# A change to a kernel

A Trainium2 kernel in Tile. Each change is traced through the code before it is run; then its result is given, and at the end why.

## The inputs

From the reference program:

~~~python
D_MODEL = 1024
BATCH = 1
SEQ = 256
DEPTH = 1
D_MIX = D_MODEL
HEAD_DIM = 64
SB_HEADS = 8
SB_WIDTH = SB_HEADS * HEAD_DIM
SG_HEADS = 8
SG_WIDTH = SG_HEADS * HEAD_DIM
D_IN = 3 * SB_WIDTH + 2 * SG_WIDTH
CHUNK = 128
Q_BLOCK = 128
N_GROUPS = 4
EXPERTS_PER_GROUP = 8
TOP_K = 2
D_EXPERT = 512
EPS = 1e-6
DA_HEADS = 4
DA_DIM = 64
NSA_HEADS = 8
NSA_GROUPS = 2
NSA_DIM = 64
NSA_CMP_BLOCK = 32
NSA_SEL_BLOCK = 64
NSA_TOPN = 16
NSA_WINDOW = 512
NSA_CMP_HIDDEN = 256
MEM_LEN = 256
CA_HEADS = 4
CA_DIM = 128
PEER_HEADS = 8
PEER_NKEYS = 128
PEER_EXPERTS = PEER_NKEYS * PEER_NKEYS
PEER_DKEY = 256
PEER_TOPK = 16
PEER_CHUNK = 128
DA_QK = DA_HEADS * 2 * DA_DIM
DA_V = DA_HEADS * 2 * DA_DIM
NSA_Q = NSA_HEADS * NSA_DIM
NSA_KV = 6 * NSA_GROUPS * NSA_DIM
NSA_G = NSA_HEADS * 3
IN_SIZES = (DA_QK, DA_QK, DA_V, NSA_Q, NSA_KV, NSA_G, D_MODEL, D_MODEL)
IN_TOTAL = DA_QK * 2 + DA_V + NSA_Q + NSA_KV + NSA_G + 2 * D_MODEL
_drawn_inputs = setup_inputs
def setup_inputs(seed=0):
    out = dict(first_inputs(seed))
    for name, value in second_inputs(seed + 1).items():
        if name != "x":
            out[name + "_2"] = value
    return out
def setup_inputs(seed=0):
    import zlib
    import numpy as np
    out = dict(_drawn_inputs(seed))
    spreads = {}
    factors = {'sg_norm_g': 4.612,
     'b_spatial': 3.265,
     'sb_out_norm_g': 3.105,
     'sg_out_norm_g': 3.976,
     'ffn_norm_g': 2.678,
     'b_router_group': 4.22,
     'b_router_expert': 4.327,
     'norm_mix_2': 4.17,
     'diff_subln_2': 5.756,
     'nsa_cmp_pos_2': 3.514,
     'nsa_ck_w1_2': 2.689,
     'nsa_ck_w2_2': 2.679,
     'norm_cross_2': 8.0,
     'norm_mem_2': 8.0,
     'norm_ffn_2': 45.961,
     'norm_final_2': 8.027}
    for name, (base, spread) in spreads.items():
        noise = np.random.default_rng([zlib.crc32(name.encode()), seed]).standard_normal(out[name].shape)
        drawn = base * np.exp(spread * noise) if base else spread * noise
        out[name] = __import__('jax').numpy.asarray(drawn.astype(out[name].dtype))
    for name, factor in factors.items():
        out[name] = (out[name] * factor).astype(out[name].dtype)
    return out
~~~

## The kernel

This version passes the check below. Parts that the changes do not touch are left out, as marked.

~~~python
import math
import numpy as np
import concourse.bass as bass
import concourse.tile as tile
import concourse.bacc as _bacc
from concourse import mybir
from concourse.bass import ds
from concourse.masks import make_identity
F32 = mybir.dt.float32
F32R = mybir.dt.float32r
BF16 = mybir.dt.bfloat16
I32 = mybir.dt.int32
# ... lines 13 to 15 left out
AX = mybir.AxisListType
PSUM = bass.MemoryType.PSUM
D = 1024
T = 256
EPS = 1e-6
CAP = 64
N_ACT0 = 3
NEG = -1e30
# ... lines 24 to 29 stand in the diff
        self.tc, self.nc, self.I, self.out, self.dbg, self.ctx = tc, tc.nc, I, out, dbg or {}, ctx
# ... lines 31 to 37 stand in the diff
        return f"{s}_{self.cnt}"
    def const(self, shape, name, dt=F32):
        return self.cp.tile(shape, dt, tag=name, name=name)
    def keep(self, shape, name, dt=F32):
        return self.cst.tile(shape, dt, tag=name, name=name)
    def tmp(self, shape, tag, bufs=2, dt=F32):
        return self.tp.tile(shape, dt, tag=tag, name=self.nm(tag), bufs=bufs)
    def acc(self):
        return self.psp.tile([128, 512], F32, tag="acc", name=self.nm("acc"), bufs=2)
    def oacc(self):
        return self.psp.tile([128, 512], F32, tag="oa", name=self.nm("oa"), bufs=2)
    def wk(self):
        return self.psp.tile([128, 512], F32, tag="wk", name=self.nm("wk"), bufs=4)
    def act(self, dt=F32):
        return self.ap_.tile([128, 2048], dt, tag="act", name=self.nm("act"), bufs=self.n_act)
    def queue(self, *srcs, pool=None):
        self.todo += [(x, pool) for x in srcs]
        self.n_first = sum(p != "own" for _, p in self.todo) if pool == "own" else 10 ** 6
        self.fill()
    def fill(self):
        while self.todo:
# ... lines 59 to 65 stand in the diff
                if self.n_first <= self.n_w:
                    pool = "sp"
                elif not room[pool]:
# ... lines 69 to 86 stand in the diff
                    self.after(load, x)
                self.before = [load]
            self.ahead.append((t, pool))
    def next_w(self, n=None):
        r = []
        for _ in range(n or 1):
            self.fill()
            r.append(self.ahead.pop(0)[0])
        return r if n else r[0]
    def split(self, src, gp=None):
# ... lines 97 to 100 left out
        hi = self.hl.tile([128, 1024], F32R, tag="hi", name=self.nm("hi"), bufs=self.n_hi)
        lo = self.hl.tile([128, 1024], F32R, tag="lo", name=self.nm("lo"), bufs=self.n_lo)
        if len(src.shape) == 3:
            hi, lo = [z.rearrange("p (k c) -> p k c", k=src.shape[1]) for z in (hi, lo)]
# ... lines 105 to 112 left out
        mm(ps, lhsT=a[0], rhs=b[1], start=False, stop=False)
        return first, mm(ps, lhsT=a[1], rhs=b[0], start=False, stop=stop)
# ... lines 115 to 117 left out
        r = self.cst.tile([128, 8], F32, tag="rs_" + tag, name=self.nm("rs"), bufs=2)[:, :n]
# ... lines 119 to 126 left out
    def small(self, n, tag, bufs=2, dt=F32):
        return self.tp.tile([128, n], dt, tag=tag, name=self.nm(tag), bufs=bufs)
# ... lines 129 to 135 left out
                out = self.hl.tile([128, 1024], F32R, tag="hi", name=self.nm("junk"), bufs=self.n_hi)
# ... lines 137 to 142 left out
        d = _f(self.hl.tile([128, 1024], F32R, tag="lo", name=self.nm("diag"), bufs=self.n_lo))[:, :256]
        for j in range(2):
            nc.vector.tensor_scalar(d[:, j * 128:(j + 1) * 128], self.ident, rs[:, j:j + 1], None, op0=ALU.mult)
        ps = self.wk()[:, :256]
        nc.tensor.matmul(ps, lhsT=self.ones, rhs=d, start=True, stop=True)
# ... lines 148 to 152 left out
    def xpair(self, rows, gain):
        hi, lo = self.pair_tiles()
# ... lines 155 to 158 left out
    def flip(self, rows, hi, lo, g):
        nc = self.nc
        pt = self.wk()[:, :256]
# ... lines 162 to 174 left out
    def dense_T(self, wt, x, evac=None, gp=None, ps=None):
        ps = (ps or self.acc)().rearrange("p (n t) -> p n t", n=2)
        for n in range(2):
            hi, lo = wt[n] if isinstance(wt, list) else self.part_T(wt, n, gp)
# ... lines 179 to 183 left out
    def dense_R(self, wt, x, evac=None, gp=None):
        ps = self.acc().rearrange("p (j c) -> p j c", j=2)
        w = wt if isinstance(wt, list) else [self.part_R(wt, kh, gp) for kh in range(2)]
        w = [[z.rearrange("p (k c) -> p k c", k=4) for z in p] for p in w]
        for k in range(8):
            hi, lo = w[k // 4]
# ... lines 190 to 196 left out
    def half_R(self, wt, ch, o, evac):
        hi, lo = self.half(wt, ch)
        ps = self.acc().rearrange("p (j c) -> p j c", j=2)
# ... lines 200 to 204 left out
    def add_scaled(self, i, rs):
        def evac(ps):
            for j in range(2):
                X = self.X[:, j, i * 256:(i + 1) * 256]
                self.nc.vector.scalar_tensor_tensor(X, ps[:, j, :], rs[:, j:j + 1], X, op0=ALU.mult, op1=ALU.add)
        return evac
    def add_x(self, i):
        X = self.X[:, :, i * 256:(i + 1) * 256]
        return lambda ps: self.nc.vector.tensor_tensor(X, X, ps, op=ALU.add)
    def after(self, a, b):
        a, b = [getattr(z, "ins", z) for z in (a, b)]
        self.tc.add_manual_dep(a, b.name, mybir.DependencyInfo(
            mybir.DependencyClass.NoSync, mybir.DependencyReason.DATA), reason="order on one engine")
# ... lines 218 to 223 left out
        self.ident = c([128, 128], "ident")
# ... lines 225 to 229 left out
        self.iota = c([128, 128], "iota")
        nc.gpsimd.iota(self.iota, pattern=[[1, 128]], base=0, channel_multiplier=0,
                       allow_small_or_imprecise_dtypes=True)
# ... lines 233 to 239 left out
    def phase_a(self):
        nc, I = self.nc, self.I
# ... lines 242 to 250 left out
        X = self.X
# ... lines 252 to 288 left out
        rs = self.rstd(ss, 2, D, "x")
# ... lines 290 to 334 left out
        live = {}
        def scores(h):
            n, po = h // 2, 64 * (h % 2)
            kh, qh = kT[po:po + 64, n, :], qT[po:po + 64, n, :]
            z = self.wk()[:, :384]
            nc.tensor.matmul(z[:, :256], lhsT=kh[:, :128], rhs=qh, start=True, stop=True)
            nc.tensor.matmul(z[:, 256:], lhsT=kh[:, 128:], rhs=qh[:, 128:], start=True, stop=True)
            e = self.tmp([128, 384], "sb_e")
            self.after(nc.scalar.activation(e, z, AF.Abs), sets)
            nc.scalar.activation(e, e, AF.Exp, scale=-1.0)
            nc.scalar.activation(e, e, AF.Ln, bias=1.0)
            sp = self.tmp([128, 384], "sb_sp")
            nc.vector.scalar_tensor_tensor(sp, z, 0.0, e, op0=ALU.max, op1=ALU.add)
            lb = self.tmp([128, 384], "sb_lb", bufs=3)
            nc.vector.scalar_tensor_tensor(lb, z, 0.0, e, op0=ALU.min, op1=ALU.subtract)
            nc.vector.tensor_tensor(diag(sp), diag(sp), up2, op=ALU.mult)
            live[h] = sp, lb
# ... lines 352 to 360 left out
        def values(h):
            lb = live.pop(h)[1]
            hc = slice(h * 64, (h + 1) * 64)
            nc.tensor.matmul(o_ps[0][:, hc], lhsT=lb[:, :128], rhs=v[:, 0, hc], start=True, stop=True)
            nc.tensor.matmul(o_ps[1][:, hc], lhsT=lb[:, 128:256], rhs=v[:, 0, hc], start=True, stop=False)
            nc.tensor.matmul(o_ps[1][:, hc], lhsT=lb[:, 256:], rhs=v[:, 1, hc], start=False, stop=True)
# ... lines 367 to 400 left out
        nc.vector.tensor_tensor(wrl, wr, _f(wrh), op=ALU.subtract)
# ... lines 402 to 407 left out
        sq = self.small(8, "sq").rearrange("p (j i) -> p j i", j=2)
        for i in range(4):
            if i % 2 == 0:
                w = self.next_w()
            self.half_R(w, i % 2, o, self.add_scaled(i, r))
            for f in todo:
                f()
            todo = [logits(k) for k in range(2 * i - 2, 2 * i) if k >= 0]
# ... lines 416 to 421 stand in the diff
        nc.vector.tensor_reduce(ss, sq, axis=AX.X, op=ALU.add)
        self.save("h1", lambda o: nc.sync.dma_start(o.rearrange("(j p) d -> p j d", p=128), X))
        rs = self.rstd(ss, 2, D, "x")
        lT = self.tmp([128, 384], "sb_e")[:36, :256]
        nc.vector.tensor_copy(lT, lps)
        ps = self.wk()[:, :72].rearrange("p (j c) -> p j c", j=2)
        lg = self.const([128, 2, 36], "lg")
        for j in range(2):
# ... lines 430 to 448 stand in the diff
        b4 = lambda a: a[:, :, None].to_broadcast([128, 2, 4])
        i32 = self.iota[:, None, :32].to_broadcast([128, 2, 32])
        gl = lg[:, :, :4]
        gm = c([128, 2], "gm")
        V.tensor_reduce(gm, gl, axis=AX.X, op=ALU.max)
        goh = c([128, 2, 4], "goh")
        V.tensor_tensor(goh, gl, b4(gm), op=ALU.is_equal)
        V.scalar_tensor_tensor(goh, goh, -64.0, self.iota[:, None, :4].to_broadcast([128, 2, 4]),
                               op0=ALU.mult, op1=ALU.add)
        gp = c([128, 2], "gp")
        V.tensor_reduce(gp, goh, axis=AX.X, op=ALU.min)
        V.tensor_tensor(goh, goh, b4(gp), op=ALU.not_equal)
# ... lines 461 to 474 left out
        V.tensor_tensor(msk, oh[0], oh[1], op=ALU.add)
        self.slot = self.am.tile([128, 2, 32], F32, tag="slot", name="slot")
        for j in range(2):
# ... lines 478 to 481 left out
            V.scalar_tensor_tensor(self.slot[:, j], ps, 1.0, msk[:, j], op0=ALU.add, op1=ALU.mult)
        self.P = {0: self.slots(0)}
        ge = c([128, 2, 4], "ge")
        V.tensor_tensor(ge, gl, b4(gm), op=ALU.subtract)
        nc.scalar.activation(ge, ge, AF.Exp)
        gw = c([128, 2], "gw")
        V.tensor_reduce(gw, ge, axis=AX.X, op=ALU.add)
        w = c([128, 2, 2], "w01")
# ... lines 490 to 496 stand in the diff
        self.comb = self.am.tile([128, 2, 32], F32, tag="comb", name="comb")
        for a in range(2):
            V.tensor_tensor(oh[a], oh[a], w[:, :, a:a + 1].to_broadcast([128, 2, 32]), op=ALU.mult)
        V.tensor_tensor(self.comb, oh[0], oh[1], op=ALU.add)
        ps = self.wk()[:, :32]
        nc.tensor.matmul(ps, lhsT=self.ones, rhs=msk[:, 0, :], start=True, stop=False)
        nc.tensor.matmul(ps, lhsT=self.ones, rhs=msk[:, 1, :], start=False, stop=True)
        most = c([128, 1], "most")
        V.tensor_reduce(most, ps, axis=AX.X, op=ALU.max)
        self.most = self.am.tile([1, 1], I32, tag="most_i", name="most_i")
        V.tensor_copy(self.most, most[:1])
# ... lines 508 to 517 stand in the diff
        n = nc.values_load(self.most[0:1, 0:1], min_val=0, max_val=T)
        def load(src, i):
            tag, bufs = (("hi", self.n_hi), ("lo", self.n_lo))[i % 2]
            t = _f(self.hl.tile([128, 1024], F32R, tag=tag, name=self.nm("ov_w"), bufs=bufs))
            nc.sync.dma_start(t, src.rearrange("o p f -> p (o f)"))
            return t
        with tc.If(n > CAP):
            ov = self.const([128, 2, 32], "ov")
            nc.vector.tensor_scalar(ov, self.slot, float(CAP), None, op0=ALU.is_gt)
            nc.vector.tensor_mul(ov, ov, self.comb)
            xT = self.act().rearrange("p (k t) -> p k t", k=8)
            xs = self.act().rearrange("p (j d) -> p j d", j=2)
            nc.vector.tensor_tensor(xs, _f(self.xsh), _f(self.xsl), op=ALU.add)
            xr = xs.rearrange("p j (q k) -> p j k q", k=8)
            for k in range(8):
                pt = self.wk()[:, :256]
# ... lines 534 to 536 left out
            with tc.For_i(0, 32, 1) as e:
# ... lines 538 to 550 left out
                for j in range(2):
# ... lines 552 to 554 left out
                    pt = self.wk()
# ... lines 556 to 562 left out
                for k in range(4):
                    w = load(I["w_down"][ds(e, 1), :, k * 1024:(k + 1) * 1024], k)
                    for j in range(2):
                        for hf in range(2):
                            nc.tensor.matmul(y[j][hf], lhsT=hT[j][:, k, :], rhs=w[:, hf * 512:(hf + 1) * 512],
                                             start=(k == 0), stop=(k == 3))
                for j in range(2):
                    for hf in range(2):
                        sl = slice(hf * 512, (hf + 1) * 512)
                        nc.vector.tensor_tensor(self.X[:, j, sl], self.X[:, j, sl], y[j][hf], op=ALU.add)
    def moe(self):
# ... lines 574 to 583 stand in the diff
            xe = [self.act().rearrange("p (k s) -> p k s", k=4) for _ in range(2)]
            vh = self.xsh.rearrange("p j (q k) -> p j k q", k=8)
            vl = self.xsl.rearrange("p j (q k) -> p j k q", k=8)
            def gather(hf):
                sl = slice(hf * 256, (hf + 1) * 256)
# ... lines 589 to 602 left out
            def back():
                for b in range(2):
                    pt = self.wk()
# ... lines 606 to 621 left out
            for pr in range(4):
# ... lines 623 to 640 left out
                pt = self.wk()
                sv = s.rearrange("p (f k) -> p k f", k=4)
                for k in range(4):
                    nc.tensor.transpose(pt[:, k * 128:(k + 1) * 128], sv[:, k, :], self.ident)
                ht = self.tmp([128, 512], "mo_h")
                nc.scalar.activation(ht, pt, AF.Copy)
                hT = ht.rearrange("p (k s) -> p k s", k=4)
                yh = self.hl.tile([128, 1024], F32R, tag="hi", name=self.nm("yh"), bufs=self.n_hi)
# ... lines 649 to 661 stand in the diff
                for hf in range(2):
                    sl = slice(hf * 512, (hf + 1) * 512)
                    nc.scalar.activation(yh[:, sl], y[hf], AF.Copy)
                    nc.vector.tensor_tensor(yl[:, sl], y[hf], _f(yh[:, sl]), op=ALU.subtract)
                for hf in range(2):
                    sl = slice(hf * 512, (hf + 1) * 512)
                    for j in range(2):
                        bk = self.wk()
                        lt = PT[:, pr, j * 128:(j + 1) * 128]
# ... lines 671 to 683 stand in the diff
        kv = self.act().rearrange("p (a n) -> p a n", a=2)
        self.kmT = kv[:, 0].rearrange("p (h t) -> p h t", h=4)
        self.vm = kv[:, 1].rearrange("p (j c) -> p j c", j=2)
        yield
        def ev(ps):
            for j in range(2):
                nc.scalar.activation(self.vm[:, j, i * 256:(i + 1) * 256], ps[:, j, :], AF.Copy, scale=rs[:, j:j + 1])
        for i in range(2):
            self.dense_T(self.next_w(), mT, lambda ps: nc.vector.tensor_tensor(
# ... lines 693 to 698 left out
        I = self.I
# ... lines 700 to 707 left out
        for g, nm in ((a, "norm_mix_2"), (self.g2, "final_norm_g")):
            self.nc.scalar.dma_start(g, self.I[nm].rearrange("(p k) -> p k", k=8))
        self.nc.vector.tensor_mul(self.g2, self.g2, a)
    def split_first(self):
        w = self.next_w().rearrange("p (k n c) -> p n k c", k=8, n=2)
        hi, lo = [self.act(F32R).rearrange("p (n k c) -> p n k c", n=2, k=8) for _ in range(2)]
        for n in range(2):
            self.nc.scalar.activation(hi[:, n], w[:, n], AF.Copy)
            self.nc.gpsimd.tensor_tensor(lo[:, n], w[:, n], _f(hi[:, n]), op=ALU.subtract)
        self.w_first = [(hi[:, n], lo[:, n]) for n in range(2)]
    def queue_p(self):
        I = self.I
        self.queue(*([I["peer_wq_2"][i] for i in range(8)] + [I["peer_u_2"][i] for i in range(64)]
# ... lines 721 to 727 stand in the diff
        nc.vector.tensor_scalar(b, m, -1.0, None, op0=ALU.mult)
        nc.scalar.activation(p, p, AF.Exp, bias=b, accum_out=l)
        return p
    def phase_c(self):
        nc, I, X, V = self.nc, self.I, self.X, self.nc.vector
# ... lines 733 to 739 stand in the diff
        pos = self.const([128, 16], "pos")
        nc.sync.dma_start(pos, I["nsa_cmp_pos_2"])
        wgb = self.tmp([128, 192], "wgb", bufs=1)
        nc.sync.dma_start(wgb, I["w_gb_2"])
        w2 = self.const([128, 2, 2, 64], "w2")
        nc.sync.dma_start(w2[:, 0], I["nsa_ck_w2_2"])
        nc.sync.dma_start(w2[:, 1], I["nsa_cv_w2_2"])
        g_cross = self.const([128, 8], "g_cross")
        self.before.append(nc.sync.dma_start(g_cross, I["norm_cross_2"].rearrange("(k p) -> p k", p=128)))
        self.queue(*self.wc[2:])
# ... lines 750 to 752 left out
        xs = act().rearrange("p (j d) -> p j d", j=2)
# ... lines 754 to 757 left out
        for _ in range(2):
            V.tensor_mul(ss, ss, r1)
        rs = self.rstd(ss, 2, D, "y")
# ... lines 761 to 776 left out
        neg = (ng[:, :128], ng[:, 128:])
# ... lines 778 to 812 left out
        V.tensor_tensor(wgl, wgb, _f(wgh), op=ALU.subtract)
# ... lines 814 to 818 left out
        qbT = vq[:, 1].rearrange("p (r t) -> p r t", r=4)
        okv = act()
        oa = okv[:, :1024].rearrange("p (j c) -> p j c", j=2)
        kT2 = okv[:, 1024:1536].rearrange("p (b t) -> p b t", b=2)
        v2 = okv[:, 1536:].rearrange("p (j b c) -> p j b c", j=2, b=2)
# ... lines 824 to 842 left out
        def heads_a(hs):
            for h in hs:
                for j in range(2):
                    nk = (j + 1) * 128
                    pp = []
                    for c in range(2):
                        ps = self.wk()[:, :nk]
                        cs = slice(64 * c, 64 * c + 64)
# ... lines 851 to 858 left out
                    pt = self.wk()[:, :nk]
# ... lines 860 to 862 left out
                    pT = self.tmp([128, 512], "t2", bufs=3)
# ... lines 864 to 869 left out
        def end_a():
            for j in range(2):
                ss = self.small(4, "da_ss")
                junk = self.wk()
                for h in range(4):
                    hs_ = slice(h * 128, (h + 1) * 128)
                    nc.scalar.activation(junk[:, hs_], o_ps[j][:, hs_], AF.Square, accum_out=ss[:, h:h + 1])
                r = self.rstd(ss, 4, 128, "da")
                V.tensor_tensor(oa[:, j].rearrange("p (h d) -> p h d", h=4),
                                o_ps[j].rearrange("p (h d) -> p h d", h=4),
# ... lines 880 to 886 stand in the diff
                    for g in range(2):
                        V.tensor_tensor(tbT[64 * lp:64 * lp + 64, n, :, :, g], pv[64 * g:64 * g + 64, lp],
                                        pos[64 * lp:64 * lp + 64, :, None].to_broadcast([64, 16, 8]), op=ALU.add)
        def qb(i):
            def ev(ps):
                for n in range(2):
                    V.scalar_tensor_tensor(qbT[:, 2 * i + n, :], ps[:, n, :], qsc[:, 2 * i + n:2 * i + n + 1], rsb,
                                           op0=ALU.mult, op1=ALU.mult)
            return lambda: self.dense_T(self.next_w(), xT, ev)
        qkv_b = [lambda: self.dense_T(self.next_w(), xT, ev_c),
                 lambda: self.dense_T(self.next_w(), xT, lambda ps: V.tensor_tensor(kT2, ps, rsb2, op=ALU.mult)),
                 rows(v2.rearrange("p j b c -> p j (b c)"), 0), lambda: compress(), lambda: gates(), qb(0), qb(1)]
        sg = self.const([128, 2, 8, 3], "sg")
        def gates():
            hrs = self.small(2, "hrs")
            V.tensor_scalar(hrs, rs, 0.5, None, op0=ALU.mult)
# ... lines 903 to 909 stand in the diff
                nc.tensor.transpose(ps[:, j, :], gt[:, j * 128:(j + 1) * 128], self.ident[:24, :24])
            for j in range(2):
                nc.scalar.activation(sg[:, j].rearrange("p h b -> p (h b)"), ps[:, j, :], AF.Tanh,
                                     scale=hrs[:, j:j + 1])
            V.tensor_scalar(sg, sg, 0.25, 0.25, op0=ALU.mult, op1=ALU.add)
        hTc = self.const([128, 2, 2, 16], "hTc")
        kc = self.const([128, 8], "kc")
        hv4 = self.const([128, 2, 2, 4, 8], "hv4")
        vrep = self.const([64, 64], "vrep")
# ... lines 919 to 925 stand in the diff
                    nc.tensor.matmul(ps[32 * b:32 * b + 16, :256], lhsT=tbT[:, b, k].rearrange("p c g -> p (c g)"),
                                     rhs=w1[(k // 8) * 2 + b][:, k % 8, :], start=(k == 0), stop=(k == 15))
            for b in range(2):
                nc.scalar.activation(hid[32 * b:32 * b + 16], ps[32 * b:32 * b + 16, :256], AF.Gelu)
            for b in range(2):
                pt = self.wk()
                for k in range(2):
                    nc.tensor.transpose(pt[:, k * 16:(k + 1) * 16], hid[32 * b:32 * b + 16, k * 128:(k + 1) * 128],
                                        self.ident[32 * b:32 * b + 16, 32 * b:32 * b + 16])
                V.tensor_copy(hTc[:, b].rearrange("p k c -> p (k c)"), pt[:, :32])
# ... lines 936 to 959 left out
        def nsa():
            cT = []
            for j in range(2):
                qs = slice(j * 128, (j + 1) * 128)
                pc = [self.wk() for _ in range(2)]
                for r in range(4):
                    for g in range(2):
                        cs = slice(64 * g, 64 * g + 64)
# ... lines 968 to 975 left out
                V.tensor_reduce(m, s, axis=AX.X, op=ALU.max)
                V.tensor_tensor(s, s, m[:, :, None].to_broadcast([128, 8, 8]), op=ALU.subtract)
                nc.scalar.activation(s, s, AF.Exp)
                V.tensor_reduce(m, s, axis=AX.X, op=ALU.add)
                V.reciprocal(m, m)
                V.tensor_tensor(m, m, sg[:, j, :, 0], op=ALU.mult)
                V.tensor_tensor(s, s, vb[:, j, None, :].to_broadcast([128, 8, 8]), op=ALU.mult)
                V.tensor_tensor(s, s, m[:, :, None].to_broadcast([128, 8, 8]), op=ALU.mult)
                pt = self.wk()
                nc.tensor.transpose(pt[:64, :128], s.rearrange("p h c -> p (h c)"), self.ident)
# ... lines 986 to 1031 stand in the diff
                g2 = gT[b][:, 2 * i:2 * i + 2, :]
                V.tensor_tensor(g2, ps, rsb2, op=ALU.mult)
                nc.scalar.activation(g2, g2, AF.Tanh, scale=0.5)
            return lambda: self.dense_T(self.next_w(), xT, ev)
        def branch(o, evac):
            w = self.next_w()
            for ch in range(2):
                hi, lo = self.half(w, ch)
# ... lines 1040 to 1051 left out
        def branch_a(q):
            def ev(ch, ps):
                m = gT[0][:, q * 4 + ch * 2:q * 4 + ch * 2 + 2, :]
                V.scalar_tensor_tensor(m, m, 1.0, ps, op0=ALU.add, op1=ALU.mult)
# ... lines 1056 to 1063 stand in the diff
        obT = obT[:, 0], obT[:, 1]
        for j in range(2):
            js = slice(j * 128, (j + 1) * 128)
            o4 = on_ps[j].rearrange("p (r t) -> p r t", r=4)
            nc.scalar.activation(obT[0][:, :, js], o4, AF.Copy)
            V.tensor_tensor(obT[1][:, :, js], o4, _f(obT[0][:, :, js]), op=ALU.subtract)
# ... lines 1070 to 1090 left out
        rs = self.rstd(self.sumsq(lambda j: X[:, j, :], act().rearrange("p (j d) -> p j d", j=2)), 2, D, "x")
        V.tensor_scalar(rs, rs, CA_SCALE, None, op0=ALU.mult)
# ... lines 1093 to 1098 left out
        def scores(h):
            ps = self.wk().rearrange("p (j m) -> p j m", j=2)
            for j in range(2):
                nc.tensor.matmul(ps[:, j, :], lhsT=qcT[:, h, j * 128:(j + 1) * 128], rhs=self.kmT[:, h, :],
                                 start=True, stop=True)
            m = self.small(2, "ca_m")
            V.tensor_reduce(m, ps, axis=AX.X, op=ALU.max)
            V.tensor_mul(m, m, mrs)
            l = self.small(2, "ca_l")
            p = prob[h] = self.tmp([128, 512], "t2", bufs=3).rearrange("p (j m) -> p j m", j=2)
            for j in range(2):
                nc.scalar.activation(p[:, j, :], ps[:, j, :], AF.Exp, bias=m[:, j:j + 1], scale=rs[:, j:j + 1],
                                     accum_out=l[:, j:j + 1])
            V.reciprocal(l, l)
            for j in range(2):
                V.tensor_scalar(p[:, j, :], p[:, j, :], l[:, j:j + 1], None, op0=ALU.mult)
        def turn(h):
            p = prob.pop(h)
            pt = self.wk().rearrange("p (m t) -> p m t", m=2)
# ... lines 1118 to 1120 left out
            pT = pTs[h] = self.tmp([128, 512], "t2", bufs=3).rearrange("p (m t) -> p m t", m=2)
            V.tensor_copy(pT, pt)
        def values(h):
            pT = pTs.pop(h)
            po = self.wk()[:, :256]
            for mt in range(2):
                nc.tensor.matmul(po, lhsT=self.vm[:, mt, h * 128:(h + 1) * 128], rhs=pT[:, mt, :],
                                 start=(mt == 0), stop=(mt == 1))
            nc.scalar.activation(oc[:, 0, h, :], po, AF.Copy)
            V.tensor_tensor(oc[:, 1, h, :], po, _f(oc[:, 0, h, :]), op=ALU.subtract)
# ... lines 1131 to 1144 left out
    def peer(self):
        nc, I, X, V = self.nc, self.I, self.X, self.nc.vector
# ... lines 1147 to 1151 left out
        at = [0]
# ... lines 1153 to 1159 left out
        xs = xe.rearrange("p (j d) -> p j d", j=2)
# ... lines 1161 to 1170 left out
        rs = self.rstd(ss, 2, D, "x")
# ... lines 1172 to 1177 left out
        QE = 32
# ... lines 1179 to 1189 left out
        hk, hf = part(128, U32), part(128)
# ... lines 1191 to 1211 left out
        def tables():
            i16 = self.iota[:, :16]
            for j in range(2):
# ... lines 1215 to 1219 left out
                for c in range(2):
# ... lines 1221 to 1232 left out
                    pt = self.wk()
# ... lines 1234 to 1243 left out
                pt = self.wk()
# ... lines 1245 to 1248 left out
        def weights():
            wide = lambda z: z[:, None, :].to_broadcast([128, 4, 128])
            for t0 in range(0, T, 4):
# ... lines 1252 to 1256 left out
                gs = [self.tmp([128, 256], "tk", bufs=2).rearrange("p (t i) -> p t i", t=2) for _ in range(2)]
# ... lines 1258 to 1264 left out
                for u in range(2):
# ... lines 1266 to 1271 left out
                    for q in range(4):
                        lo = max(n - q * QE, 0)
# ... lines 1274 to 1303 left out
        for i in range(64):
# ... lines 1305 to 1307 left out
            for e in range(2):
                hi, lo = [z.rearrange("p (k e) -> p k e", k=8) for z in
# ... lines 1310 to 1333 left out
        ps = [[self.acc() for _ in range(2)], [self.oacc() for _ in range(2)]]
        halves = lambda j: [(j, hf) for hf in range(2)]
        def products(i, out, pin=False):
            s, hi, lo = parts[i]
# ... lines 1338 to 1344 left out
        def add(j, hf):
# ... lines 1346 to 1349 left out
        def end(j):
            V.tensor_tensor(ss[:, 2 * j:2 * j + 1], ss[:, 2 * j:2 * j + 1], ss[:, 2 * j + 1:2 * j + 2], op=ALU.add)
            rs = self.rstd(ss[:, 2 * j:2 * j + 1], 1, D, "x")
# ... lines 1353 to 1387 left out
def build(tc, I, out, dbg=None, parts="amcp"):
    from contextlib import ExitStack
    with ExitStack() as ctx:
        K = _Kernel(tc, I, out, ctx, dbg)
        K.n_hi, K.n_lo, K.n_own, K.n_w, K.n_am, K.n_act = 3, 3, 3, 7, 0, 8
        K.cp = K.cst
        K.own = ctx.enter_context(tc.tile_pool(name="own", bufs=1, side="right"))
# ... lines 1395 to 1398 left out
        K.X = K.xp.enter_context(tc.tile_pool(name="xp", bufs=1, side="right")).tile(
# ... lines 1400 to 1402 left out
        K.hl = ctx.enter_context(tc.tile_pool(name="hl", bufs=1))
        with ExitStack() as c1:
            K.sp = c1.enter_context(tc.tile_pool(name="stream", bufs=1))
            K.ap_ = c1.enter_context(tc.tile_pool(name="act", bufs=1))
            with tc.tile_pool(name="am", bufs=1) as K.am:
                K.n_am = int("m" in parts)
                if "a" in parts:
                    with tc.tile_pool(name="tmp_a", bufs=1) as K.tp:
                        K.cp = K.tp
                        K.phase_a()
                if "m" in parts:
                    with tc.tile_pool(name="tmp_m", bufs=1) as K.tp:
# ... lines 1415 to 1423 left out
                elif "b" in parts:
                    with tc.tile_pool(name="tmp_m", bufs=1) as K.tp:
# ... lines 1426 to 1433 left out
            if "c" in parts:
                with tc.tile_pool(name="tmp_c", bufs=1) as K.tp:
                    K.cp = K.tp
                    K.phase_c()
        if "p" in parts:
            with ExitStack() as c1:
                K.hp = c1.enter_context(tc.tile_pool(name="h", bufs=1))
                K.ap_ = c1.enter_context(tc.tile_pool(name="xt", bufs=1))
                K.tp = K.cp = c1.enter_context(tc.tile_pool(name="tmp_p", bufs=1))
# ... lines 1443 to 1497 left out
    I = {n: nc.dram_tensor(n, v.shape, mybir.dt.from_np(v.dtype), kind="ExternalInput").ap() for n, v in arrays.items()}
# ... lines 1499 to 1503 left out
~~~

## The check

Each version is built for the chip and then run in the instruction-level simulator with its race detector on. The run must end, and the outputs must be finite and agree with the reference within bounds. A version can fail by a data race, a semaphore race, a deadlock, NaN or inf, wrong values, a read of memory that it has not written, or a refusal by the build. The simulator fills memory that was never written with NaN and refuses most reads of bytes that still belong to an earlier tile. Tile gives a tile its slot at its first write; tiles of one tag take their slots in the order in which the code first writes them, while other ready work may be reordered; a deadlock over slots is found when the kernel is built.

## Change 1, to the kernel above

~~~diff
--- before.py
+++ after.py
@@ -24,6 +24,7 @@
 CA_SCALE = 128 ** -0.5
 def _f(ap):
     return ap.bitcast(F32)
+M0 = 9
 N_END = 3
 class _Kernel:
     def __init__(self, tc, I, out, ctx, dbg=None):
@@ -31,7 +32,7 @@
         pool = lambda name, **k: ctx.enter_context(tc.tile_pool(name=name, bufs=1, **k))
         self.cst = pool("cst")
         self.psp = pool("psp", space=PSUM)
-        self.cnt = self.n_split = self.n_load = 0
+        self.cnt = self.n_split = self.n_load = self.free_hl = 0
         self.todo, self.ahead, self.before = [], [], []
     def nm(self, s):
         self.cnt += 1
@@ -59,7 +60,8 @@
             src, pool = self.todo[0]
             room = {p: n - sum(q == p for _, q in self.ahead)
                     for p, n in (("own", self.n_own), ("sp", self.n_w), ("am", self.n_am))}
-            room["act"] = 1
+            room["act"], room["lo"] = 1, self.free_hl
+            room["hi"] = self.free_hl
             if pool is None:
                 at = self.n_load % (self.n_own + self.n_w + self.n_am)
                 pool = "own" if at < self.n_own else "sp" if at < self.n_own + self.n_w else "am"
@@ -69,18 +71,24 @@
                     pool = "own" if pool == "sp" else "sp"
             if not room[pool]:
                 return
-            self.n_load += pool != "act"
+            self.n_load += pool not in ("act", "hi", "lo")
             self.n_first -= self.todo.pop(0)[1] != "own"
             if pool == "act":
                 t = self.act()
+            elif pool in ("hi", "lo"):
+                t = [_f(self.hl.tile([128, 1024], F32R, tag=pool, name=self.nm("w" + pool),
+                                     bufs=self.n_hi if pool == "hi" else self.n_lo)) for _ in range(2)]
             else:
                 at, tag, bufs = {"own": (self.own, "wo", self.n_own), "sp": (self.sp, "w", self.n_w),
                                  "am": (self.am, "wa", self.n_am)}[pool]
                 t = at.tile([128, 2048], F32, tag=tag, name=self.nm("w"), bufs=bufs)
-            t2 = t.rearrange("p (a d) -> p a d", a=2)
-            cut = [(t2, src)] if len(src.shape) == 3 else [(t, src)]
-            if self.n_load == 1:
-                cut = [(t2[:, a], src.rearrange("p (a d) -> p a d", a=2)[:, a]) for a in range(2)]
+            if len(src.shape) == 3:
+                cut = [(t.rearrange("p (a d) -> p a d", a=2), src)]
+            elif isinstance(t, list) or self.n_load == 1:
+                z = t if isinstance(t, list) else (t[:, :1024], t[:, 1024:])
+                cut = [(z[a], src[:, a * 1024:(a + 1) * 1024]) for a in range(2)]
+            else:
+                cut = [(t, src)]
             for dst, x in cut:
                 load = self.nc.sync.dma_start(dst, x)
                 for x in self.before:
@@ -416,6 +424,8 @@
             for j in range(2):
                 nc.scalar.activation(self.wk()[:, :256], X[:, j, i * 256:(i + 1) * 256], AF.Square,
                                      accum_out=sq[:, j, i:i + 1])
+        self.free_hl = 1
+        self.fill()
         for f in todo + [logits(k) for k in (6, 7)]:
             f()
         ss = self.small(2, "ss")
@@ -430,19 +440,19 @@
             nc.tensor.transpose(ps[:, j, :], lT[:, j * 128:(j + 1) * 128], self.ident[:36, :36])
         for j in range(2):
             nc.vector.scalar_tensor_tensor(lg[:, j, :], ps[:, j, :], rs[:, j:j + 1], br, op0=ALU.mult, op1=ALU.add)
-        xs = self.act().rearrange("p (j d) -> p j d", j=2)
         self.xsh = self.act(F32R).rearrange("p (j d) -> p j d", j=2)
         self.xsl = self.act(F32R).rearrange("p (j d) -> p j d", j=2)
         for j in range(2):
-            nc.scalar.activation(xs[:, j], X[:, j], AF.Copy, scale=rs[:, j:j + 1])
-            nc.scalar.activation(self.xsh[:, j], xs[:, j], AF.Copy)
-            nc.gpsimd.tensor_tensor(self.xsl[:, j], xs[:, j], _f(self.xsh[:, j]), op=ALU.subtract)
+            nc.scalar.activation(self.xsh[:, j], X[:, j], AF.Copy, scale=rs[:, j:j + 1])
+            nc.gpsimd.scalar_tensor_tensor(self.xsl[:, j], X[:, j], rs[:, j:j + 1], _f(self.xsh[:, j]), op0=ALU.mult,
+                                           op1=ALU.subtract)
         self.route(lg)
     def queue_pair(self, p, n_act=0):
         w = [self.I[nm][2 * p + e, :, kh * 2048:(kh + 1) * 2048]
              for nm in ("w_gate", "w_up", "w_down") for kh in range(2) for e in range(2)]
-        self.queue(*w[:12 - n_act])
-        self.queue(*w[12 - n_act:], pool="act")
+        at = {a: "act" for a in range(10 - n_act, 10)} | {10: "hi", 11: "lo"} if n_act else {}
+        for a in range(12):
+            self.queue(w[a], pool=at.get(a))
     def route(self, lg):
         nc, V = self.nc, self.nc.vector
         c = self.const
@@ -490,7 +500,7 @@
         V.tensor_tensor(w, top[:, :, :2], top[:, :, :1].to_broadcast([128, 2, 2]), op=ALU.subtract)
         nc.scalar.activation(w, w, AF.Exp)
         ws = c([128, 2], "ws")
-        V.tensor_reduce(ws, w, axis=AX.X, op=ALU.add)
+        self.after(V.tensor_reduce(ws, w, axis=AX.X, op=ALU.add), self.last_P)
         V.tensor_mul(ws, ws, gw)
         V.reciprocal(ws, ws)
         V.tensor_tensor(w, w, ws[:, :, None].to_broadcast([128, 2, 2]), op=ALU.mult)
@@ -508,10 +518,11 @@
     def slots(self, g):
         P = self.hl.tile([128, 1024], F32R, tag="hi", name=self.nm("P"), bufs=self.n_hi)
         P = P.rearrange("p (j e c) -> p j e c", j=2, e=8)
-        for j in range(2):
-            self.nc.vector.tensor_tensor(P[:, j], self.iota[:, None, 1:CAP + 1].to_broadcast([128, 8, CAP]),
-                                         self.slot[:, j, g * 8:(g + 1) * 8, None].to_broadcast([128, 8, CAP]),
-                                         op=ALU.is_equal)
+        for e in range(0, 8, 4):
+            for j in range(2):
+                self.last_P = self.nc.vector.tensor_tensor(
+                    P[:, j, e:e + 4], self.iota[:, None, 1:CAP + 1].to_broadcast([128, 4, CAP]),
+                    self.slot[:, j, g * 8 + e:g * 8 + e + 4, None].to_broadcast([128, 4, CAP]), op=ALU.is_equal)
         return P
     def overflow(self):
         nc, tc, I = self.nc, self.tc, self.I
@@ -574,10 +585,11 @@
         nc, I, X = self.nc, self.I, self.X
         for p in range(1, 16):
             self.queue_pair(p)
-            if p < 5:
-                self.queue(I["w_cross_kv_2"][p - 1])
+            if 0 <= p - M0 - 1 < 4:
+                self.queue(I["w_cross_kv_2"][p - M0 - 1])
         self.gains_c()
         memory = self.memory()
+        next(memory)
         for g in range(4):
             P = self.P.pop(g) if g in self.P else self.slots(g)
             Pm = P.rearrange("p j e c -> p j (e c)")
@@ -649,13 +661,13 @@
                 yl = self.hl.tile([128, 1024], F32R, tag="lo", name=self.nm("yl"), bufs=self.n_lo)
                 y = [self.oacc() for _ in range(2)]
                 for kh in range(2):
-                    w = [z.rearrange("p (k f) -> p k f", k=2) for z in self.next_w(2)]
+                    w = [z if isinstance(z, list) else (z[:, :1024], z[:, 1024:]) for z in self.next_w(2)]
                     for hf in range(2):
                         for k in range(2):
                             for e in range(2):
                                 nc.tensor.matmul(y[hf][e * 64:(e + 1) * 64, :],
                                                  lhsT=hT[:, kh * 2 + k, e * 64:(e + 1) * 64],
-                                                 rhs=w[e][:, k, hf * 512:(hf + 1) * 512],
+                                                 rhs=w[e][k][:, hf * 512:(hf + 1) * 512],
                                                  start=(kh + k == 0), stop=(kh + k == 2))
                 if pr == 0:
                     back()
@@ -671,13 +683,14 @@
                         nc.tensor.matmul(bk, lhsT=lt, rhs=yh[:, sl], start=True, stop=False)
                         nc.tensor.matmul(bk, lhsT=lt, rhs=yl[:, sl], start=False, stop=True)
                         nc.vector.tensor_tensor(X[:, j, sl], X[:, j, sl], bk, op=ALU.add)
-                if p < 5:
+                if 0 <= p - M0 < 5:
                     next(memory)
     def memory(self):
         nc, I = self.nc, self.I
         g_mem = self.gain("norm_mem_2")
         mr = self.act().rearrange("p (j d) -> p j d", j=2)
         nc.scalar.dma_start(mr, I["mem_2"].rearrange("(j p) d -> p j d", p=128))
+        yield
         rs = self.rstd(self.sumsq(lambda j: mr[:, j, :], "hi"), 2, D, "m")
         rsb = self.over_tokens(rs)[:, None, :].to_broadcast([128, 2, 256])
         mT = self.xpair(mr, g_mem)
@@ -721,7 +734,7 @@
                      + [I["peer_v_2"][i].rearrange("a p d -> p a d") for i in range(64)]), pool="own")
     def softmax_rows(self, ps, neg, slope, n, l):
         nc = self.nc
-        p = self.tmp([128, 256], "da_p", bufs=6)[:, :n]
+        p = self.tmp([128, 256], "da_p", bufs=8)[:, :n]
         m = self.small(1, "sm_m", bufs=4)
         nc.vector.tensor_tensor_reduce(p, ps, neg, slope, -3e38, op0=ALU.add, op1=ALU.max, accum_out=m)
         b = self.small(1, "sm_b", bufs=4)
@@ -733,7 +746,7 @@
         act = self.act
         fg = act()[:, :1024]
         self.bcast(nc.sync, fg, I["final_norm_g"])
-        dl = self.const([128, 256], "dl")
+        dl = self.tmp([128, 256], "hid", bufs=1)
         self.bcast(nc.sync, dl, I["diff_lambda_2"])
         sub = self.const([128, 1], "sub")
         nc.sync.dma_start(sub, I["diff_subln_2"].rearrange("(p o) -> p o", o=1))
@@ -880,7 +893,7 @@
                                 r[:, :, None].to_broadcast([128, 4, 128]), op=ALU.mult)
         def ev_c(ps):
             for n in range(2):
-                t = self.tmp([128, 256], "da_p", bufs=6)
+                t = self.tmp([128, 256], "da_p", bufs=8)
                 V.tensor_tensor(t, ps[:, n, :], rsb, op=ALU.mult)
                 pv = t.rearrange("q (c l p) -> q p l c", c=8, p=2)
                 for lp in range(2):
@@ -903,7 +916,7 @@
             ps = self.wk()[:24, :256]
             for k in range(8):
                 self.mm3(ps, (wgh[:, k, :], wgl[:, k, :]), (xT[0][:, k, :], xT[1][:, k, :]), k == 0, k == 7)
-            gt = self.tmp([128, 256], "da_p", bufs=6)[:24]
+            gt = self.tmp([128, 256], "da_p", bufs=8)[:24]
             V.tensor_copy(gt, ps)
             ps = self.wk()[:, :48].rearrange("p (j c) -> p j c", j=2)
             for j in range(2):
@@ -919,7 +932,7 @@
         vbd = self.const([64, 8, 64], "vbd")
         def compress():
             w1 = [w.rearrange("p (k f) -> p k f", k=8) for w in self.next_w(4)]
-            hid = self.tmp([64, 256], "hid", bufs=1)
+            hid = self.tmp([128, 256], "hid", bufs=1)[:64]
             ps = self.wk()
             for k in range(16):
                 for b in range(2):
@@ -986,46 +999,56 @@
                 c = self.tmp([64, 128], "cm_T")
                 V.tensor_copy(c, pt[:64, :128])
                 cT.append(c)
-                yield
-            for r in range(4):
-                for j in range(2):
-                    nk = (j + 1) * 128
-                    qs = slice(j * 128, (j + 1) * 128)
-                    ps = [self.wk().rearrange("p (b k) -> p b k", b=2) for _ in range(2)]
+            live = {}
+            def scores(r, j):
+                nk = (j + 1) * 128
+                qs = slice(j * 128, (j + 1) * 128)
+                ps = [self.wk().rearrange("p (b k) -> p b k", b=2) for _ in range(2)]
+                for b in range(2):
+                    for g in range(2):
+                        cs = slice(64 * g, 64 * g + 64)
+                        nc.tensor.matmul(ps[g][:, b, :nk], lhsT=qbT[cs, r, qs], rhs=kT2[cs, b, :nk],
+                                         start=True, stop=True)
+                live[r, j] = []
+                for g in range(2):
+                    h = 4 * g + r
+                    l = self.small(2, "na_l", bufs=4)
+                    pp = [self.softmax_rows(ps[g][:, b, :nk], neg[j], 2.0 ** -(h + 1), nk, l[:, b:b + 1])
+                          for b in range(2)]
+                    V.reciprocal(l, l)
+                    V.tensor_tensor(l, l, sg[:, j, h, 1:3], op=ALU.mult)
                     for b in range(2):
-                        for g in range(2):
-                            cs = slice(64 * g, 64 * g + 64)
-                            nc.tensor.matmul(ps[g][:, b, :nk], lhsT=qbT[cs, r, qs], rhs=kT2[cs, b, :nk],
-                                             start=True, stop=True)
-                    pT = []
-                    for g in range(2):
-                        h = 4 * g + r
-                        l = self.small(2, "na_l", bufs=4)
-                        pp = [self.softmax_rows(ps[g][:, b, :nk], neg[j], 2.0 ** -(h + 1), nk, l[:, b:b + 1])
-                              for b in range(2)]
-                        V.reciprocal(l, l)
-                        V.tensor_tensor(l, l, sg[:, j, h, 1:3], op=ALU.mult)
-                        pt = self.wk().rearrange("p (b k) -> p b k", b=2)
-                        for b in range(2):
-                            V.tensor_scalar(pp[b], pp[b], l[:, b:b + 1], None, op0=ALU.mult)
-                            for kt in range(j + 1):
-                                nc.tensor.transpose(pt[:, b, kt * 128:(kt + 1) * 128],
-                                                    pp[b][:, kt * 128:(kt + 1) * 128], self.ident)
-                        t = self.tmp([128, 512], "t2", bufs=3).rearrange("p (b k) -> p b k", b=2)
-                        nc.scalar.activation(t[:, :, :nk], pt[:, :, :nk], AF.Copy)
-                        pT.append(t)
-                    rs_ = slice(r * 128, (r + 1) * 128)
-                    gs = [slice(64 * g, 64 * g + 64) for g in range(2)]
-                    for g in range(2):
-                        nc.tensor.matmul(on_ps[j][gs[g], rs_], lhsT=vbd[:, 4 * g + r, :], rhs=cT[j],
-                                         start=True, stop=False)
+                        V.tensor_scalar(pp[b], pp[b], l[:, b:b + 1], None, op0=ALU.mult)
+                    live[r, j].append(pp)
+            def values(r, j):
+                nk = (j + 1) * 128
+                pT = []
+                for pp in live.pop((r, j)):
+                    pt = self.wk().rearrange("p (b k) -> p b k", b=2)
                     for b in range(2):
                         for kt in range(j + 1):
-                            for g in range(2):
-                                nc.tensor.matmul(on_ps[j][gs[g], rs_], lhsT=v2[:, kt, b, gs[g]],
-                                                 rhs=pT[g][:, b, kt * 128:(kt + 1) * 128],
-                                                 start=False, stop=(b == 1 and kt == j))
-                    yield
+                            nc.tensor.transpose(pt[:, b, kt * 128:(kt + 1) * 128],
+                                                pp[b][:, kt * 128:(kt + 1) * 128], self.ident)
+                    t = self.tmp([128, 512], "t2", bufs=3).rearrange("p (b k) -> p b k", b=2)
+                    nc.scalar.activation(t[:, :, :nk], pt[:, :, :nk], AF.Copy)
+                    pT.append(t)
+                rs_ = slice(r * 128, (r + 1) * 128)
+                gs = [slice(64 * g, 64 * g + 64) for g in range(2)]
+                for g in range(2):
+                    nc.tensor.matmul(on_ps[j][gs[g], rs_], lhsT=vbd[:, 4 * g + r, :], rhs=cT[j],
+                                     start=True, stop=False)
+                for b in range(2):
+                    for kt in range(j + 1):
+                        for g in range(2):
+                            nc.tensor.matmul(on_ps[j][gs[g], rs_], lhsT=v2[:, kt, b, gs[g]],
+                                             rhs=pT[g][:, b, kt * 128:(kt + 1) * 128],
+                                             start=False, stop=(b == 1 and kt == j))
+            steps = [(r, j) for r in range(4) for j in range(2)]
+            for i in range(9):
+                if i < 8:
+                    scores(*steps[i])
+                if i:
+                    values(*steps[i - 1])
         gT = [act().rearrange("p (n t) -> p n t", n=8) for _ in range(2)]
         def gate(b, i):
             def ev(ps):
@@ -1056,8 +1079,7 @@
             return lambda: branch(oaT, ev)
         turn_a()
         on_ps = [self.oacc() for _ in range(2)]
-        for _ in nsa():
-            pass
+        nsa()
         for f in ([gate(0, i) for i in range(4)] + [branch_a(q) for q in range(2)] + [gate(1, i) for i in range(4)]):
             f()
         obT = act(F32R).rearrange("p (a k t) -> p a k t", a=2, k=4)
~~~

### Trace

1. The hunks, in order.
- Constant `M0 = 9`; counter `free_hl = 0`.
- `fill`: new pools "hi" and "lo", each giving a list of two [128, 1024] tiles of tag `hi` or `lo` (3 slots each), loaded by two sync DMAs.
- `phase_a`: `free_hl = 1` and `fill()` after the output projection loop.
- `phase_a` end: `xs` removed; `xsh` written from `X` with `scale=rs`; `xsl` written by `nc.gpsimd.scalar_tensor_tensor` with pointer scalar `rs[:, j:j+1]`.
- `queue_pair`: with `n_act`, items 10 and 11 go to "hi" and "lo".
- `route`: manual order from the `ws` reduce to `self.last_P`.
- `slots`: four half-size `is_equal` writes instead of two.
- `moe`: cross-kv weights queued after pairs 10 to 13; one early `next(memory)`; `w` as column halves; `memory` stepped at p = 9 to 13; a new `yield` in `memory`.
- `da_p` bufs 6 to 8; `dl` moved to tag `hid`; `hid` widened to [128, 256].
- `nsa`: generator turned into `scores`/`values` with a lag of one step.

2. Queue placement. With `N_ACT0 = 3`, `at` is {7, 8, 9: "act", 10: "hi", 11: "lo"}. For `n_act = 0` the conditional covers the whole union, so `at = {}` and `pool=None`. Items 10 and 11 are `w_down`, kh = 1, e = 0 and 1. In the w_down loop `w[e][k][:, hf*512:...]` picks columns k·1024 + hf·512, the same bytes as the old `rearrange("p (k f)", k=2)`. `room["hi"]` stays 1 after allocation, but only one item per tag is ever queued. The call `queue_pair(0, ...)` is left out.

3. Do tags `hi` and `lo` run out of slots? Write order of `hi` after the new `fill()`: whi0, whi1, then `P` of `slots(0)`: 3 of 3 slots. `yh` of pair 0 is first written after the y matmuls, which are the last readers of whi0 and whi1, so it gets a slot. `lo`: wlo0, wlo1, one spare, then `yl` likewise after the y matmuls. `logits(6)` and `logits(7)` run after the `fill()`; their bodies are left out, and one spare slot per tag remains for them. `gather` and `back` are left out too. The printed lines show no cycle here.

4. The GpSimd instruction. Operands `X[:, j]`, `rs[:, j:j+1]`, `_f(xsh[:, j])` and `xsl[:, j]` are all SBUF, so the PSUM ban on GpSimd is not touched. The Trainium skill's "VectorE: DVE Perf Modes" names `scalar_tensor_tensor` among Vector instructions, and every use in the passing kernel is on `nc.vector`. Whether GpSimd accepts it with a pointer scalar and a float32r output, the Trainium skill does not say. This stays an open build risk, not a finding. The value, X·rs minus the rounded high part, equals the old one.

5. Direction of `after`. `after(a, b)` calls `add_manual_dep(a, b.name, ...)`. In `fill`, `self.after(load, x)` takes `x` from `self.before`, earlier instructions, so `a` follows `b`; `self.after(nc.scalar.activation(...), sets)` agrees. The `ws` reduce therefore follows the last `P` write. `self.P = {0: self.slots(0)}` comes before it in `route`, so `last_P` exists, both are VectorE, and the edge points along program order. No cycle forms.

6. `slots` indices: e = 0, 4; `P[:, j, e:e+4]` with `slot[:, j, g*8+e : g*8+e+4]`; for g = 3, e = 4 the range is 28:32, inside 32. All 8 experts are written for both j.

7. Stepping `memory`. Printed yields: the new one, one after `kv`, and later ones left out. The old code called `next` for p = 0 to 4: five calls. The new code has one early call plus p = 9 to 13: six calls against one more yield, consistent. Weight order: the old code queued kv0 after pair 1 and consumed it in the second call, at the end of p = 1. Now `p - M0 - 1 = 0` gives p = 10, and the matching call is at the end of p = 10; kv3 is queued after pair 13 and taken at p = 13. The stream order holds.

8. `act` slots, 8 in all. Tiles in write order: three weight tiles (7, 8, 9), `xsh`, `xsl`, `mr`, `xe[0]`, `xe[1]`: 8 of 8 during pair 0, given that `xs` is gone. `mr` is loaded at once, since earlier phase-a tiles release without depending on `moe`. The weight tiles release during pair 0. `mr` is held to p = 9: live are `xsh`, `xsl`, `mr`, two or four `xe`, then `mT` from `xpair` and `kv`. With group 2's two `xe`: 2 + 1 + 2 + pair tiles + 1; `pair_tiles` is left out, and two tiles give 8. The old code met a similar count at p = 0 with three weight tiles just released. The place of the `overflow` call is left out; it needs two `act` tiles.

9. `dl` and `hid` share one slot. `dl` is written at the head of `phase_c` by the broadcast DMA; `hid` is first written by the Gelu in `compress`. The readers of `dl` are left out; its 256 values are the lambda parameters of `diff_lambda_2`. If a reader were issued after `compress` and depended on it a cycle would form, but no printed line reads `dl` late. `hid[32*b:32*b+16]` reads only rows the Gelu wrote.

10. Space in `tmp_c`: `da_p` grows 2 × 1 KiB; `dl` gives back 1 KiB; `hid` stays 1 KiB per partition. Net +1 KiB; the total cannot be formed.

11. The `nsa` pipeline, `da_p`. i = 0: `scores(0,0)` writes tiles 1 to 4. i = 1: `scores(0,1)` writes 5 to 8, then `values(0,0)` reads 1 to 4. i = 2: `scores(1,0)` needs four slots, freed by `values(0,0)`. i = 8: only `values(3,1)`. The peak is 8 of 8, and each release precedes the need in program order.

12. `wk` banks, 4 slots. `scores` takes two, released by the `tensor_tensor_reduce` reads in `softmax_rows`; `values` takes two `pt`, released by the ScalarE copy. At i = 1 the scores hold two and `values(0,0)` two: 4. The row tiles g = 0, 1 write separate tiles `ps[g]`, as before. `na_l`, `sm_m`, `sm_b` are finished inside `scores`; `t2` uses two of three inside `values`; both `cT` tiles fit two slots.

13. Accumulation in `on_ps[j]`. `values` keeps the order (r, j). Each group starts with `start=True` on partitions 64g to 64g+63, different quadrants for g = 0 and 1, and finishes before the next r starts in that bank. The Trainium skill's "PSUM — Partial Sum Buffer" states that a starting matmul clears bits and not data, so earlier r columns survive. `t[:, :, :nk]` is read only up to `kt = j`, within what was copied.

14. Weighing. The slot counts of steps 3, 8 and 11 are exactly full but close on the printed lines. Open risks are a build refusal of the GpSimd `scalar_tensor_tensor` (step 4), and a slot deadlock through left-out users of `hi`, `lo` or `act`. Neither follows from a printed line. The riskiest new access is the load of w_down halves into `hi`/`lo`, closed by `yh` and `yl` being first written only after the y matmuls that release them. The forecast is a pass, with the GpSimd instruction the most likely cause should it fail.

Verdict before the run: it passes the check (chance of passing: 50 in 100).

### Result

The version was refused by the build.

~~~text
ValueError: I-1478: Engine Pool is invalid for TensorScalarPtr instruction. Must be DVE. A scalar_tensor_tensor runs only on the Vector engine (DVE), and the compiler refuses the program. Use nc.vector.scalar_tensor_tensor
  line 1523, in kernel: build(tc, I, out)
  line 1434, in build: K.phase_a()
  line 447, in phase_a: nc.gpsimd.scalar_tensor_tensor(self.xsl[:, j], X[:, j], rs[:, j:j + 1], _f(self.xsh[:, j]), op0=ALU.mult,
~~~

## Trying a fix

Step 4 named this risk. Instruction I-1478, refused as TensorScalarPtr on Engine Pool, is the `nc.gpsimd.scalar_tensor_tensor` into `self.xsl[:, j]` at line 447 of `phase_a`; the message demands DVE. It is the only printed call of that operation on `nc.gpsimd`.

~~~diff
--- before.py
+++ after.py
@@ -445,5 +445,5 @@
         for j in range(2):
             nc.scalar.activation(self.xsh[:, j], X[:, j], AF.Copy, scale=rs[:, j:j + 1])
-            nc.gpsimd.scalar_tensor_tensor(self.xsl[:, j], X[:, j], rs[:, j:j + 1], _f(self.xsh[:, j]), op0=ALU.mult,
+            nc.vector.scalar_tensor_tensor(self.xsl[:, j], X[:, j], rs[:, j:j + 1], _f(self.xsh[:, j]), op0=ALU.mult,
                                            op1=ALU.subtract)
         self.route(lg)
~~~

The Vector engine accepts this operation, as other printed calls with `rs[:, j:j + 1]` show, and the operands and arithmetic stay as the change wrote them. No tile, slot or byte is added, and `xs` stays removed. The build stopped inside `phase_a`, so the later hunks are untried: the full `act` tag, the `hi` and `lo` loads, the `tmp_c` space and the delayed `values` could each hide a second fault. A pass is more likely than not. Chance of passing: 77 in 100.

The patched version passed the check.

The run confirms that the refusal came only from the engine of this call. The patch cures the fault for the check, and the later hunks passed with it, though none was tested alone. `xs` stays removed and no order is added beyond the VectorE queue. Given up is GpSimd's share: the subtraction can no longer run beside VectorE work. No other printed place needs mending. The patched version was not run on a chip.

## Why change 1 failed

The rule comes from the message: a `scalar_tensor_tensor` belongs to the Vector engine. The pairing of instruction and engine decides the case, whatever memory the operands are in. Before the change, ScalarE had already applied `scale=rs[:, j:j + 1]` into `xs`, so GpSimd had only a `tensor_tensor` of two tensors to run, with no pointer scalar.

On a chip. The build refuses this version, so no program exists and nothing reaches a chip.

The trace in hindsight. Step 4 reached the line and left it undecided: "This stays an open build risk, not a finding." Step 14 then forecast a pass while naming it the likeliest cause of failure. The one rule that the trace confirmed for the instruction was that its operands avoided PSUM.

Step 14's "Neither follows from a printed line" understates the printed evidence for the refusal. The refused line is printed in the diff, and the printed evidence leaned towards refusal. Every printed `scalar_tensor_tensor` of the passing kernel is on VectorE, and its printed GpSimd compute is only `tensor_tensor` and `iota`. The Trainium skill's "GPSIMD Engine Reference" names `tensor_tensor`, `tensor_copy`, `memset`, `iota` and `tensor_reduce` for that engine. A refusal at build of an instruction on its engine does not depend on the schedule, so this risk should have weighed more in the forecast.

The second risk named, a slot deadlock through users of `hi`, `lo` or `act`, did not appear in the patched version. That version keeps the loads into `hi` and `lo`, has no `xs`, and holds `mr` to p = 9, so the conclusion of step 8 that the `act` tiles fit is borne out.

To carry over. When a change fuses operations into a different instruction on GpSimd, check that this instruction is known to run on that engine, and not only that its operands avoid PSUM. `scalar_tensor_tensor` runs on VectorE only, and the build refuses it on Pool.
